# A change to a kernel

A Trainium2 kernel in Tile for eight cores. Each change is traced through the code before it is run; then its result is given, and at the end why.

## The inputs

From the reference program:

~~~python
D_MODEL = 1024
BATCH = 1
SEQ = 1024
DEPTH = 1
CHUNK = 64
Q_BLOCK = 128
EPS = 1e-6
MLSTM_HEADS = 4
MLSTM_HD = D_MODEL // MLSTM_HEADS
MLSTM_W = MLSTM_HEADS * MLSTM_HD
CONV_K = 4
DIFF_HEADS = 8
DIFF_HD = D_MODEL // (2 * DIFF_HEADS)
DIFF_W = DIFF_HEADS * 2 * DIFF_HD
RET_HEADS = 4
RET_HD = D_MODEL // RET_HEADS
RET_W = RET_HEADS * RET_HD
FFN_HIDDEN = -(-8 * D_MODEL // (3 * 256)) * 256
IN_SIZES = (MLSTM_W, MLSTM_W, MLSTM_W, MLSTM_W, MLSTM_HEADS, MLSTM_HEADS,
            DIFF_W, DIFF_W, DIFF_W,
            RET_W, RET_W, RET_W, RET_W,
            3 * D_MODEL)
N_IN = sum(IN_SIZES)
kernel_name = "hybrid_mlstm_diffattn_retention_block"
_drawn_inputs = setup_float32
def setup_float32(seed: int = 0) -> dict:
    key = jax.random.key(0)
    ks = jax.random.split(key, 16)
    f32 = jnp.float32
    def nrm(kk, shape, scale):
        return jax.random.normal(kk, shape, f32) * scale
    x = nrm(ks[0], (BATCH, SEQ, D_MODEL), 1.0)
    norm_gains = 1.0 + nrm(ks[1], (DEPTH, 4, D_MODEL), 0.05)
    w_in = nrm(ks[2], (DEPTH, D_MODEL, N_IN), D_MODEL ** -0.5)
    mlstm_conv = nrm(ks[3], (DEPTH, CONV_K, 2 * MLSTM_W), CONV_K ** -0.5)
    f_bias = jnp.broadcast_to(jnp.linspace(3.0, 6.0, MLSTM_HEADS, dtype=f32), (DEPTH, MLSTM_HEADS))
    i_bias = jnp.zeros((DEPTH, MLSTM_HEADS), f32)
    mlstm_gate_bias = jnp.stack([i_bias, f_bias], axis=1) + nrm(ks[4], (DEPTH, 2, MLSTM_HEADS), 0.1)
    diff_lambda = nrm(ks[5], (DEPTH, 4, DIFF_HD), 0.1)
    diff_subln = 1.0 + nrm(ks[6], (DEPTH, 2 * DIFF_HD), 0.05)
    w_mlstm_out = nrm(ks[7], (DEPTH, MLSTM_W, D_MODEL), MLSTM_W ** -0.5)
    w_diff_out = nrm(ks[8], (DEPTH, DIFF_W, D_MODEL), DIFF_W ** -0.5)
    w_ret_out = nrm(ks[9], (DEPTH, RET_W, D_MODEL), RET_W ** -0.5)
    w_out = nrm(ks[10], (DEPTH, D_MODEL, D_MODEL), D_MODEL ** -0.5)
    w_ffn_in = nrm(ks[11], (DEPTH, D_MODEL, 2 * FFN_HIDDEN), D_MODEL ** -0.5)
    w_ffn_out = nrm(ks[12], (DEPTH, FFN_HIDDEN, D_MODEL), FFN_HIDDEN ** -0.5)
    return {"x": x, "norm_gains": norm_gains, "w_in": w_in, "mlstm_conv": mlstm_conv,
            "mlstm_gate_bias": mlstm_gate_bias, "diff_lambda": diff_lambda,
            "diff_subln": diff_subln, "w_mlstm_out": w_mlstm_out, "w_diff_out": w_diff_out,
            "w_ret_out": w_ret_out, "w_out": w_out, "w_ffn_in": w_ffn_in,
            "w_ffn_out": w_ffn_out}
def setup_float32(seed=0):
    import zlib
    import numpy as np
    out = dict(_drawn_inputs(seed))
    spreads = {}
    factors = {}
    for name, (base, spread) in spreads.items():
        noise = np.random.default_rng([zlib.crc32(name.encode()), seed]).standard_normal(out[name].shape)
        drawn = base * np.exp(spread * noise) if base else spread * noise
        out[name] = __import__('jax').numpy.asarray(drawn.astype(out[name].dtype))
    for name, factor in factors.items():
        out[name] = (out[name] * factor).astype(out[name].dtype)
    return out
def setup_inputs():
    return {k: jnp.asarray(v).astype(jnp.bfloat16) for k, v in setup_float32(0).items()}
~~~

## The kernel

This version passes the check below.

~~~python
from contextlib import ExitStack
import ml_dtypes
import numpy as np
import concourse.bass as bass
from concourse import mybir
from concourse.kernels.custom_comms.mesh import tile_mesh_alltoall_device
from concourse.libnrt import PhysicalAddress
from concourse.replica_groups import get_dma_mask_from_physical, logical_to_physical_core_id
F32 = mybir.dt.float32
BF16 = mybir.dt.bfloat16
ALU = mybir.AluOpType
ACT = mybir.ActivationFunctionType
AX = mybir.AxisListType
D = 1024
S = 1024
P = 128
KB = D // P
NT = S // P
HID = 2816
EPS = 1e-6
GROUPS = [list(range(8))]
LAM_INIT = 0.2
NSC = 16
RT = 2.0 ** -6 / (256.0 * EPS) ** 0.5
def input_shard_spec():
    return {}
def _tables():
    sc = np.zeros((8, P, NSC), np.float32)
    for c in range(8):
        m = c < 4
        sc[c, :, 0] = 1.0 if m else 0.0
        sc[c, :, 1] = 0.0 if m else 1.0
        sc[c, :, 2] = 0.0 if m else 20.0
        sc[c, :, 3] = 0.0 if m else 8.0 * RT
        sc[c, :, 4] = 8.0 * RT if m else 0.0
        gam = 1.0 - 2.0 ** (-5.0 - (c - 4))
        sc[c, :, 5] = 0.0 if m else np.log(gam / (1.0 - gam))
        sc[c, :, 6] = 0.5 if m else 0.0
        sc[c, :, 7] = 0.0 if m else 0.5
        sc[c, :, 8] = -np.log(16.0)
        sc[c, :, 9] = 2.0 ** -6 if m else 0.0
        sc[c, :, 10] = np.log(2.0 ** -12)
    pos = np.arange(S)
    ka = np.zeros((8, 64, S), np.float32)
    qa = np.zeros((8, 64, S), np.float32)
    bd = np.zeros((8, 2, P, P), np.float32)
    q = np.arange(P)[:, None]
    k = np.arange(P)[None, :]
    for c in range(8):
        s = 2.0 ** -(c + 1)
        ka[c, 0] = s * (pos // P) * P
        ka[c, 1] = s * (pos % P)
        ka[c, 2] = 1.0
        ka[c, 3] = 1.0
        ka[c, 32] = 1.0
        qa[c, 0] = 1.0
        qa[c, 1] = 1.0
        qa[c, 2] = -s * (pos // P) * P
        qa[c, 3] = -s * (pos % P)
        cor = np.where(k > q, -2.0 * s * (k - q), 0.0)
        cor = np.where((k // 64) <= (q // 64), cor, -1e30)
        bd[c, 0] = cor
        bd[c, 1] = cor.T
    bf = ml_dtypes.bfloat16
    return sc, ka.astype(bf), qa.astype(bf), bd.astype(bf), np.eye(P).astype(bf)
def kernel(tc, ins, outs):
    nc = tc.nc
    with ExitStack() as es:
        _emit(tc, nc, ins, outs[0], es)
def _emit(tc, nc, ins, out, es):
    sc_np, ka_np, qa_np, bd_np, id_np = _tables()
    sc_d = nc.inline_tensor(sc_np)
    ka_d = nc.inline_tensor(ka_np)
    qa_d = nc.inline_tensor(qa_np)
    bd_d = nc.inline_tensor(bd_np)
    id_d = nc.inline_tensor(id_np)
    x = ins["x"][0]
    gains = ins["norm_gains"][0]
    w_in = ins["w_in"][0]
    conv = ins["mlstm_conv"][0]
    gbias = ins["mlstm_gate_bias"][0]
    dlam = ins["diff_lambda"][0]
    subln = ins["diff_subln"]
    w_outs = [ins["w_mlstm_out"][0], ins["w_diff_out"][0], ins["w_ret_out"][0]]
    w_out = ins["w_out"][0]
    w_f1 = ins["w_ffn_in"][0]
    w_f2 = ins["w_ffn_out"][0]
    pid = nc.partition_id()
    half = pid // 4
    head = pid % 4
    const = es.enter_context(tc.sbuf_pool(name="const", bufs=1))
    mem = es.enter_context(tc.sbuf_pool(name="mem", bufs=1))
    work = es.enter_context(tc.sbuf_pool(name="work", bufs=2))
    psum = es.enter_context(tc.psum_pool(name="psum", bufs=1))
    def at(kb, shape, dt, name):
        return mem.tile(shape, dt, name=name, offset=int(kb * 1024))
    turn = {"a": 0, "b": 0, "c": 0}
    def bank(kind, first, count, banks):
        n = turn[kind]
        turn[kind] += 1
        return psum.tile([P, 512 * banks], F32, name=f"ps{kind}{n}", offset=2048 * (first + n % count * banks))
    def big():
        return bank("a", 0, 2, 2)
    def single():
        return bank("c", 0, 4, 1)
    def small():
        return bank("b", 4, 4, 1)
    eng = mybir.EngineType
    es.enter_context(tc.manual_schedule(engines={eng.PE, eng.SP}))
    def cols(dst, c0, n):
        nc.sync.dma_start(out=dst, in_=w_in[:, bass.ds(c0, n)].rearrange("(k p) n -> p k n", p=P))
    xts = []
    def load_x(t):
        xt = at(131 + 2 * t, [P, D], BF16, f"x{t}")
        nc.sync.dma_start(out=xt[:], in_=x[t * P:(t + 1) * P, :])
        xts.append(xt)
    for t in range(4):
        load_x(t)
    ident = const.tile([P, P], BF16, name="ident")
    nc.scalar.dma_start(out=ident[:], in_=id_d[:, :])
    gr = const.tile([32, P], BF16, name="gr")
    nc.scalar.dma_start(out=gr[:], in_=gains.rearrange("g (k p) -> (g k) p", p=P))
    wdk = at(88.75, [P, KB, 2, P], BF16, "wdk")
    cols(wdk[:, :, 1, :], pid * 128 + 5128, 128)
    cols(wdk[:, :, 0, :], pid * 128 + 4104, 128)
    for t in range(4, NT):
        load_x(t)
    wqk = at(24, [P, KB, 2, 256], BF16, "wqk")
    lbase = pid * 256 + half * 6152
    cols(wqk[:, :, 1, :], lbase + 1024, 256)
    sc = const.tile([P, NSC], F32, name="sc")
    nc.sync.dma_start(out=sc[:], in_=sc_d[bass.ds(pid, 1), :, :].rearrange("o p n -> p (o n)"))
    cvr = const.tile([8, 256], BF16, name="cvr")
    nc.sync.dma_start(out=cvr[0:4, :], in_=conv[:, bass.ds(head * 256, 256)])
    nc.sync.dma_start(out=cvr[4:8, :], in_=conv[:, bass.ds(head * 256 + 1024, 256)])
    kaug = [at(92.75 + 2 * c, [P, S], BF16, f"kaug{c}") for c in range(2)]
    qaug = [at(96.75 + 2 * c, [P, S], BF16, f"qaug{c}") for c in range(2)]
    for c in range(2):
        lo = 64 if c == 0 else 0
        nc.sync.dma_start(out=kaug[c][lo:lo + 64, :], in_=ka_d[bass.ds(pid, 1), :, :].rearrange("o r s -> (o r) s"))
        nc.sync.dma_start(out=qaug[c][lo:lo + 64, :], in_=qa_d[bass.ds(pid, 1), :, :].rearrange("o r s -> (o r) s"))
    bd = const.tile([P, 2, P], BF16, name="bd")
    nc.sync.dma_start(out=bd[:], in_=bd_d[bass.ds(pid, 1), :, :, :].rearrange("o c p n -> p (o c) n"))
    cols(wqk[:, :, 0, :], lbase, 256)
    wvg = at(80.5, [P, KB, 516], BF16, "wvg")
    for i in range(3):
        cols(wvg[:, :, i * P:(i + 1) * P], pid * 128 + 11272 + 1024 * i, 128)
    cols(wvg[:, :, 384:512], pid * 128 + 6152, 128)
    wg = const.tile([P, KB, 8], BF16, name="wg")
    nc.sync.dma_start(out=wg[:], in_=w_in[:, 4096:4104].rearrange("(k p) n -> p k n", p=P))
    gbt = const.tile([P, 8], BF16, name="gbt")
    nc.sync.dma_start(out=gbt[:], in_=gbias.rearrange("a o -> (a o)").partition_broadcast(P))
    wvo = at(32, [P, KB, 2, 256], BF16, "wvo")
    cols(wvo[:, :, 0, :], lbase + 2048, 256)
    cols(wvo[:, :, 1, :], lbase + 3072, 256)
    lamt = const.tile([P, 4, 64], BF16, name="lamt")
    nc.sync.dma_start(out=lamt[:], in_=dlam.rearrange("a b -> (a b)").partition_broadcast(P))
    sub = const.tile([P, 1], BF16, name="sub")
    nc.sync.dma_start(out=sub[:], in_=subln.rearrange("o e -> e o"))
    slots = [0, 8, 16, 163, 24, 56, 64, 80.5, 32, 40, 48, 72, 155, 131, 139, 147]
    ring = []
    for b in (0, 2, 1):
        ring += [(w_outs[b], n * 512, 512) for n in range(2)]
    ring += [(w_out, n * 512, 512) for n in range(2)]
    for c0 in range(0, HID, 512):
        ring += [(w_f1, c0, min(512, HID - c0)), (w_f1, HID + c0, min(512, HID - c0))]
    nk2 = HID // P
    for k0 in range(0, nk2, 4):
        ring.append((None, k0, min(4, nk2 - k0)))
    wr = []
    def issue(upto):
        while len(wr) < min(upto, len(ring)):
            n = len(wr)
            w, c0, wd = ring[n]
            t = at(slots[n % len(slots)], [P, KB * 512], BF16, f"wr{n}")
            if w is None:
                v = t[:].rearrange("p (k n) -> p k n", n=1024)
                nc.sync.dma_start(out=v[:, 0:wd, :], in_=w_f2[c0 * P:(c0 + wd) * P, :].rearrange("(k p) n -> p k n", p=P))
            else:
                v = t[:].rearrange("p (k n) -> p k n", n=512)
                nc.sync.dma_start(out=v[:, :, 0:wd], in_=w[:, c0:c0 + wd].rearrange("(k p) n -> p k n", p=P))
            wr.append(v)
    used = [0]
    def done(n):
        used[0] += n
        if used[0] > 2:
            issue(len(slots) + used[0])
    issue(4)
    g1b = const.tile([P, D], BF16, name="g1b")
    nc.sync.dma_start(out=g1b[:], in_=gains[1, :].partition_broadcast(P))
    g3b = const.tile([P, D], BF16, name="g3b")
    nc.sync.dma_start(out=g3b[:], in_=gains[3, :].partition_broadcast(P))
    xo = const.tile([P, D], BF16, name="xo")
    nc.sync.dma_start(out=xo[:], in_=x[bass.ds(pid * P, P), :])
    mhalf = const.tile([P, 8], F32, name="mhalf")
    ones = const.tile([P, P], F32, name="ones")
    tri = const.tile([P, P], F32, name="tri")
    idf = const.tile([P, P], F32, name="idf")
    vd = at(100.75, [P, NT, 132], BF16, "vd")
    nm = at(102.875, [P, NT, P], BF16, "nm")
    gT = const.tile([P, 32], F32, name="gT")
    hT = at(40, [P, KB, S], BF16, "hT")
    ss = const.tile([P, NT], F32, name="ss")
    def rsqrt(dst, src, scale, eps_):
        n = src.shape[-1]
        nc.vector.tensor_scalar(dst, src, scale, eps_, ALU.mult, ALU.add)
        nc.gpsimd.tensor_tensor(dst, dst, mhalf[:, 0:n], ALU.pow)
    CUT = 528
    ssv = const.tile([P, NT], F32, name="ssv")
    diag = at(70, [P, NT, P], BF16, "diag")
    def sq(t):
        jk = at(60 + 2 * (t % 4), [P, D], BF16, f"junk{t}")
        nc.scalar.activation(jk[:, CUT:D], xts[t][:, CUT:D], ACT.Square, scale=D ** -0.5, accum_out=ss[:, t:t + 1])
        nc.vector.tensor_tensor_reduce(
            out=jk[:, 0:CUT], in0=xts[t][:, 0:CUT], in1=xts[t][:, 0:CUT], scale=1.0 / D, scalar=EPS,
            op0=ALU.mult, op1=ALU.add, accum_out=ssv[:, t:t + 1])
    def norm_x(a, e):
        nc.gpsimd.tensor_add(ss[:, a:e], ss[:, a:e], ssv[:, a:e])
        nc.gpsimd.tensor_tensor(ss[:, a:e], ss[:, a:e], mhalf[:, 0:e - a], ALU.pow)
    def diag_x(t, on_act=False):
        if on_act:
            nc.scalar.mul(diag[:, t, :], ident[:], ss[:, t:t + 1])
        else:
            nc.vector.tensor_scalar(diag[:, t, :], ident[:], ss[:, t:t + 1], None, ALU.mult)
    def tr_x(g):
        for k in range(KB):
            ps = small()
            for j in range(4):
                t = g * 4 + j
                nc.tensor.matmul(ps[:, j * P:(j + 1) * P], xts[t][:, k * P:(k + 1) * P], diag[:, t, :], start=True, stop=True)
            dst = hT[:, k, g * 512:(g + 1) * 512]
            if k % 2 == 1:
                nc.scalar.mul(dst, ps[:], gT[:, k:k + 1])
            else:
                nc.vector.tensor_scalar(dst, ps[:], gT[:, k:k + 1], None, ALU.mult)
    def proj_half(ps, w, n):
        for k in range(KB):
            nc.tensor.matmul(ps, w(k), hT[:, k, n * 512:(n + 1) * 512], start=(k == 0), stop=(k == KB - 1))
    def diff_qk(n, which):
        sl_ = slice(n * 512, (n + 1) * 512)
        ps = small()
        proj_half(ps[:], lambda k: wdk[:, k, which, :], n)
        if which == 1:
            nc.scalar.copy(kaug[0][0:64, sl_], ps[0:64, :])
            nc.vector.tensor_copy(kaug[1][64:128, sl_], ps[64:128, :])
        else:
            nc.scalar.mul(qaug[0][0:64, sl_], ps[0:64, :], 0.125)
            nc.vector.tensor_scalar(qaug[1][64:128, sl_], ps[64:128, :], 0.125, None, ALU.mult)
    def warm(n, w, r):
        ps = small()
        for _ in range(n):
            nc.tensor.matmul(ps[:, 0:512], w, r, start=True, stop=True)
    with tc.manual_schedule(engines={eng.Activation, eng.DVE, eng.Pool}):
        nc.gpsimd.memset(mhalf[:], -0.5)
        nc.gpsimd.memset(nm[:], 0.0)
        nc.gpsimd.memset(ones[:], 1.0)
        nc.gpsimd.memset(vd[:, :, 128:132], 1.0)
        nc.gpsimd.affine_select(out=tri[:], in_=ones[:], pattern=[[1, P]], compare_op=ALU.is_ge,
                                fill=0.0, base=0, channel_multiplier=-1)
        nc.gpsimd.tensor_copy(idf[:], ident[:])
        gps = small()
        gpsb = gps[:].bitcast(BF16)
        warm(5, nm[:, 0, :], nm[:, 0:4, :].rearrange("p a b -> p (a b)"))
        nc.tensor.transpose(gpsb[:, 0:32], gr[:], ident[0:32, 0:32])
        warm(7, nm[:, 0, :], nm[:, 0:4, :].rearrange("p a b -> p (a b)"))
        sq(0)
        sq(1)
        sq(2)
        norm_x(0, 3)
        sq(3)
        norm_x(3, 4)
        nc.vector.tensor_copy(gT[:], gpsb[:, 0:32])
        for t in range(4):
            diag_x(t, t == 2)
        tr_x(0)
        sq(4)
        sq(5)
        diff_qk(0, 1)
        sq(6)
        sq(7)
        norm_x(4, 8)
        diff_qk(0, 0)
        for t in range(4, 8):
            diag_x(t)
    gi = const.tile([P, NT, 2], F32, name="gi")
    bias = const.tile([P, 2], F32, name="bias")
    lf = const.tile([P, NT], F32, name="lf")
    lt = const.tile([P, NT], F32, name="lt")
    pre = const.tile([P, NT + 1], F32, name="pre")
    Fc = const.tile([P, NT], F32, name="Fc")
    uc = const.tile([P, NT], F32, name="uc")
    ub = const.tile([P, NT], F32, name="ub")
    mc = const.tile([P, NT], F32, name="mc")
    enm = const.tile([P, NT], F32, name="enm")
    c8 = const.tile([NT, P], F32, name="c8")
    pm = const.tile([P, NT + 1], F32, name="pm")
    tl = const.tile([P, NT], F32, name="tl")
    Mb = at(121, [P, S], F32, "Mb")
    one = ones[:, 0:1]
    nc.gpsimd.tensor_copy(wvg[:, :, 512:513], wg[:, :, bass.ds(head, 1)])
    nc.gpsimd.tensor_copy(wvg[:, :, 513:514], wg[:, :, bass.ds(head + 4, 1)])
    for i in range(2):
        nc.gpsimd.tensor_copy(bias[:, i:i + 1], gbt[:, bass.ds(head + 4 * i, 1)])
    nc.gpsimd.tensor_scalar(bias[:], bias[:], sc[:, 0:1], None, ALU.mult)
    nc.gpsimd.tensor_add(bias[:, 1:2], bias[:, 1:2], sc[:, 5:6])
    nc.gpsimd.memset(pre[:, 0:1], 0.0)
    nc.gpsimd.memset(pm[:, 0:1], 0.0)
    rows = {}
    def row_a():
        nc.vector.tensor_scalar(lf[:], gi[:, :, 1], sc[:, 0:1], bias[:, 1:2], ALU.mult, ALU.add)
        nc.scalar.activation(lt[:], lf[:], ACT.Abs)
        nc.scalar.activation(lt[:], lt[:], ACT.Exp, scale=-1.0)
        nc.scalar.activation(lt[:], lt[:], ACT.Ln, bias=1.0)
        nc.vector.scalar_tensor_tensor(out=lf[:], in0=lf[:], scalar=0.0, in1=lt[:], op0=ALU.min, op1=ALU.subtract)
        nc.vector.tensor_tensor_scan(out=pre[:, 1:NT + 1], data0=one.to_broadcast([P, NT]), data1=lf[:], initial=0.0,
                                     op0=ALU.mult, op1=ALU.add)
        nc.vector.tensor_scalar(uc[:], gi[:, :, 0], sc[:, 0:1], bias[:, 0:1], ALU.mult, ALU.add)
    def row_b():
        ps = small()
        nc.tensor.matmul(ps[:, 0:NT], tri[:], lf[:], start=True, stop=False)
        nc.tensor.matmul(ps[:, 0:NT], ones[:], pre[:, 0:NT], start=False, stop=True)
        nc.vector.tensor_sub(uc[:], uc[:], ps[:, 0:NT])
        nc.vector.tensor_copy(Fc[:], ps[:, 0:NT])
    def row_c():
        ps = small()
        nc.tensor.matmul(ps[0:NT, 0:P], uc[:], idf[:], start=True, stop=True)
        nc.vector.tensor_tensor_scan(out=c8[:], data0=one[0:NT].to_broadcast([NT, P]), data1=ps[0:NT, 0:P], initial=0.0,
                                     op0=ALU.mult, op1=ALU.max)
        nc.vector.tensor_scalar(ub[:], uc[:], -float(np.log(16.0)), None, ALU.add)
    c3 = const.tile([72, P], BF16, name="c3")
    id3 = const.tile([72, NT], BF16, name="id3")
    cr = const.tile([NT, P], F32, name="cr")
    nc.gpsimd.memset(c3[:], 0.0)
    nc.gpsimd.tensor_add(id3[:], ident[0:72, 0:8], ident[0:72, 32:40])
    nc.gpsimd.tensor_add(id3[:], id3[:], ident[0:72, 64:72])
    def row_split():
        nc.vector.tensor_copy(c3[0:8, :], c8[:])
        nc.vector.tensor_sub(cr[:], c8[:], c3[0:8, :])
        nc.vector.tensor_copy(c3[32:40, :], cr[:])
        nc.vector.tensor_copy(c3b[:], cr[:])
        nc.vector.tensor_sub(cr[:], cr[:], c3b[:])
        nc.vector.tensor_copy(c3[64:72, :], cr[:])
    c3b = const.tile([NT, P], BF16, name="c3b")
    def row_d():
        mb = [small(), small()]
        for j in range(NT):
            nc.tensor.matmul(mb[j // 4][:, j % 4 * P:(j % 4 + 1) * P], id3[:, j:j + 1].to_broadcast([72, P]), c3[:], start=True, stop=True)
        ps = small()
        nc.tensor.matmul(ps[:, 0:NT], c8[:], idf[0:NT, 0:NT], start=True, stop=True)
        mv = [m[:].rearrange("p (j n) -> p j n", n=P) for m in mb]
        for n in range(2):
            nc.vector.tensor_copy(tl[:, n * 4:n * 4 + 4], mv[n][:, :, P - 1])
        nc.vector.tensor_tensor_scan(out=pm[:, 1:NT + 1], data0=tl[:], data1=tl[:], initial=0.0, op0=ALU.max, op1=ALU.max)
        for n in range(2):
            nc.vector.tensor_tensor(Mb[:, n * 512:(n + 1) * 512].rearrange("p (j n) -> p j n", n=P), mv[n],
                                    pm[:, n * 4:n * 4 + 4].unsqueeze(2).to_broadcast([P, 4, P]), ALU.max)
        nc.vector.tensor_tensor(mc[:], ps[:, 0:NT], pm[:, 0:NT], ALU.max)
        nc.vector.tensor_add(mc[:], mc[:], Fc[:])
        nc.scalar.activation(enm[:], mc[:], ACT.Exp, scale=-2.0, bias=sc[:, 10:11])
    taps = const.tile([P, 2, 2, 4], F32, name="taps")
    cps = small()
    cpsb = cps[:].bitcast(BF16)
    for h in range(2):
        nc.tensor.transpose(cpsb[:, h * 8:(h + 1) * 8], cvr[:, h * P:(h + 1) * P], ident[0:8, 0:8])
    nc.vector.tensor_scalar(taps[:].rearrange("p a b c -> p (a b c)"), cpsb[:, 0:16], sc[:, 6:7], None, ALU.mult)
    nc.vector.tensor_scalar(taps[:, :, :, 3], taps[:, :, :, 3], sc[:, 7:8], None, ALU.add)
    lp = const.tile([P, 2, 64], F32, name="lp")
    nc.gpsimd.tensor_mul(lp[:], lamt[:, 0:4:2, :], lamt[:, 1:4:2, :])
    ls = const.tile([P, 2], F32, name="ls")
    nc.vector.reduce_sum(ls[:], lp[:], AX.X)
    nc.scalar.activation(ls[:], ls[:], ACT.Exp)
    nlam = const.tile([P, 1], F32, name="nlam")
    nc.vector.tensor_scalar(nlam[:], ls[:, 1:2], ls[:, 0:1], -LAM_INIT, ALU.subtract, ALU.add)
    sub8 = const.tile([P, 1], F32, name="sub8")
    nc.vector.tensor_scalar(sub8[:], sub[:], 1.0 - LAM_INIT, None, ALU.mult)
    lin = {}
    def lin_qk(b, h, ns=(0, 1)):
        if 0 in ns:
            raw = at(72 + 2.25 * h, [P, S + 4], BF16, f"raw{b}{h}")
            nc.gpsimd.memset(raw[:, 0:4], 0.0)
            lin[b, h] = raw, at(56 + 4 * h, [P, S], F32, f"acc{b}{h}")
        raw, acc = lin[b, h]
        for n in ns:
            ps = small()
            proj_half(ps[:], lambda k: wqk[:, k, b, h * P:(h + 1) * P], n)
            nc.scalar.copy(raw[:, 4 + n * 512:516 + n * 512], ps[:])
            nc.scalar.mul(acc[:, n * 512:(n + 1) * 512], ps[:], taps[:, h, b, 3:4])
        if 1 not in ns:
            return
        for j in range(3):
            nc.vector.scalar_tensor_tensor(out=acc[:], in0=raw[:, j + 1:j + 1 + S], scalar=taps[:, h, b, j:j + 1],
                                           in1=acc[:], op0=ALU.mult, op1=ALU.add)
        lin[b, h] = acc
    def lin_act(b, h):
        acc = lin[b, h]
        th = at(64 + 4 * h, [P, S], F32, f"th{b}{h}")
        nc.scalar.activation(th[:], acc[:], ACT.Tanh, scale=sc[:, 0:1], bias=sc[:, 2:3])
        dst = at(104.875 + 4 * b + 2 * h, [P, S], BF16, f"lin{b}{h}")
        nc.vector.scalar_tensor_tensor(out=dst[:], in0=th[:], scalar=1.0, in1=acc[:], op0=ALU.add, op1=ALU.mult)
        lin[b, h] = dst
    tgs = at(156, [P, NT, 384], BF16, "tgs")
    def vd_gates(t):
        pg, pv = small(), small()
        for k in range(KB):
            h = hT[:, k, t * P:(t + 1) * P]
            nc.tensor.matmul(pg[:, 0:384], h, wvg[:, k, 0:384], start=(k == 0), stop=(k == KB - 1))
            nc.tensor.matmul(pv[:, 0:130], h, wvg[:, k, 384:514], start=(k == 0), stop=(k == KB - 1))
        nc.vector.tensor_copy(vd[:, t, 0:P], pv[:, 0:128])
        nc.vector.tensor_copy(gi[:, t, :], pv[:, 128:130])
        nc.scalar.activation(tgs[:, t, :], pg[:, 0:384], ACT.Tanh, scale=0.5)
    vl = at(112.875, [P, NT, 260], BF16, "vl")
    nc.vector.tensor_copy(vl[:, :, 256:257], sc[:, 9:10].to_broadcast([P, NT, 1]))
    og = at(117, [P, NT, 256], BF16, "og")
    vops = {}
    def lin_vo_half(t, g):
        if g == 0:
            vops[t] = small()
        ps = vops[t]
        for k in range(g * 4, g * 4 + 4):
            nc.tensor.matmul(ps[:], hT[:, k, t * P:(t + 1) * P], wvo[:, k, :, :].rearrange("p a b -> p (a b)"),
                             start=(k == 0), stop=(k == KB - 1))
        if g == 0:
            return
        nc.scalar.copy(vl[:, t, 0:256], ps[:, 0:256])
        tz = at(76.5 + t % 2, [P, 256], F32, f"tz{t}")
        nc.scalar.activation(tz[:], ps[:, 256:512], ACT.Tanh, scale=0.5)
        zz = at(78.5 + t % 2, [P, 256], F32, f"zz{t}")
        nc.vector.tensor_scalar(zz[:], ps[:, 256:512], sc[:, 3:4], sc[:, 4:5], ALU.mult, ALU.add)
        nc.vector.scalar_tensor_tensor(out=og[:, t, :], in0=tz[:], scalar=1.0, in1=zz[:], op0=ALU.add, op1=ALU.mult)
    mrow = [96, 32]
    def row_max(i, c):
        ps = big()
        w = (i + 1) * P
        for n in range(0, w, 512):
            e = min(n + 512, w)
            last = e == w
            nc.tensor.matmul(ps[:, n:e], qaug[c][:, i * P:(i + 1) * P], kaug[c][:, n:e], start=True, stop=not last)
            if last:
                nc.tensor.matmul(ps[:, i * P:w], ident[:], bd[:, 0, :], start=False, stop=True)
        nc.vector.tensor_reduce(nm[:, i, mrow[c]:mrow[c] + 1], ps[:, 0:w], AX.X, ALU.max, negate=True)
    def max_rows(g):
        ps = small()
        for j in range(4):
            nc.tensor.matmul(ps[:, j * P:(j + 1) * P], nm[:, g * 4 + j, :], ident[:], start=True, stop=True)
        nc.vector.tensor_copy(qaug[0][96:97, g * 512:(g + 1) * 512], ps[96:97, :])
        nc.scalar.copy(qaug[1][32:33, g * 512:(g + 1) * 512], ps[32:33, :])
    def chunks(j):
        a = j * P
        r = []
        while a < S:
            e = min(S, (a // 512 + 1) * 512)
            r.append((a, e))
            a = e
        return r
    poff = [0.25 * sum(NT - i for i in range(j)) for j in range(NT)]
    pd = [[None] * NT, [None] * NT]
    pl = [None] * NT
    late = [False]
    def score_bank(j):
        if j < 4:
            return big(), 0
        return (single() if late[0] else small()), 512
    def diff_scores(j, c):
        ps, o = score_bank(j)
        for a, e in chunks(j):
            first = a == j * P
            nc.tensor.matmul(ps[:, a - o:e - o], kaug[c][:, j * P:(j + 1) * P], qaug[c][:, a:e], start=True, stop=not first)
            if first:
                nc.tensor.matmul(ps[:, a - o:a - o + P], ident[:], bd[:, 1, :], start=False, stop=True)
        pd[c][j] = at(131 + 9 * c + poff[j], [P, S - j * P], BF16, f"pd{c}_{j}")
        nc.scalar.activation(pd[c][j][:], ps[:, j * P - o:S - o], ACT.Exp)
    def lin_scores(j):
        ps, o = score_bank(j)
        for a, e in chunks(j):
            for h in range(2):
                nc.tensor.matmul(ps[:, a - o:e - o], lin[1, h][:, j * P:(j + 1) * P], lin[0, h][:, a:e], start=(h == 0), stop=(h == 1))
        wt = at(158 + 2 * (j % 2), [P, S], BF16, f"wt{j}")
        dg = work.tile([P, P], F32, name="dg")
        nc.vector.tensor_scalar(dg[:], Mb[:, j * P:(j + 1) * P], uc[:, j:j + 1], 0.0, ALU.subtract, ALU.max)
        nc.scalar.activation(dg[:], dg[:], ACT.Exp, scale=-1.0, bias=sc[:, 8:9])
        nc.gpsimd.affine_select(out=wt[:, j * P:(j + 1) * P], in_=dg[:], pattern=[[1, P]], compare_op=ALU.is_ge,
                                fill=0.0, base=0, channel_multiplier=-1)
        if j < NT - 1:
            nc.scalar.activation(wt[:, (j + 1) * P:S], Mb[:, (j + 1) * P:S], ACT.Exp, scale=-1.0, bias=ub[:, j:j + 1])
        pl[j] = at(149 + poff[j], [P, S - j * P], BF16, f"pl{j}")
        nc.vector.tensor_mul(pl[j][:], ps[:, j * P - o:S - o], wt[:, j * P:S])
    sd = at(125, [P, NT, P], BF16, "sd")
    oa = at(88.75, [P, NT, P], F32, "oa")
    so_d = const.tile([P, NT], F32, name="so_d")
    dparts = {}
    def diff_values(i):
        ps = single()
        for c in range(2):
            for j in range(i + 1):
                nc.tensor.matmul(ps[:, c * 256:c * 256 + 129], pd[c][j][:, (i - j) * P:(i - j + 1) * P], vd[:, j, 0:129],
                                 start=(j == 0), stop=(j == i))
        rr = work.tile([P, 2], F32, name=f"rr{i % 2}")
        nc.vector.reciprocal(rr[:], ps[:, 0:512].rearrange("p (c n) -> p c n", c=2)[:, :, 128])
        o1 = work.tile([P, P], F32, name=f"o1{i % 2}")
        nc.vector.tensor_scalar(rr[:, 1:2], rr[:, 1:2], nlam[:], None, ALU.mult)
        nc.scalar.mul(o1[:], ps[:, 256:384], rr[:, 1:2])
        dparts[i] = (ps, rr, o1)
    def diff_fin(i):
        ps, rr, o1 = dparts[i]
        nc.vector.scalar_tensor_tensor(out=oa[:, i, :], in0=ps[:, 0:128], scalar=rr[:, 0:1], in1=o1[:], op0=ALU.mult, op1=ALU.add)
        jk = work.tile([P, P], BF16, name="jk2")
        nc.scalar.activation(jk[:], oa[:, i, :], ACT.Square, accum_out=so_d[:, i:i + 1])
    hds = [None] * 4
    def diff_norm(g):
        s2 = slice(g * 2, g * 2 + 2)
        rsqrt(so_d[:, s2], so_d[:, s2], 1.0 / P, EPS)
    def diff_scale(g):
        hd = work.tile([P, 2, P], BF16, name=f"hd{g % 2}")
        for d in range(2):
            nc.scalar.mul(hd[:, d, :], oa[:, g * 2 + d, :], so_d[:, g * 2 + d:g * 2 + d + 1])
        hds[g] = hd
    def diff_transpose(g):
        tp = single()
        tpb = tp[:].bitcast(BF16)
        for j in range(2):
            nc.tensor.transpose(tpb[:, j * P:(j + 1) * P], hds[g][:, j, :], ident[:])
        nc.vector.tensor_scalar(sd[:, g * 2:g * 2 + 2, :].rearrange("p a b -> p (a b)"), tpb[:, 0:256], sub8[:], None, ALU.mult)
    sl = at(127, [P, NT, 256], BF16, "sl")
    hms = [None] * NT
    parts = {}
    def lin_values(i):
        ps = small()
        for j in range(i + 1):
            nc.tensor.matmul(ps[:, 0:257], pl[j][:, (i - j) * P:(i - j + 1) * P], vl[:, j, 0:257],
                             start=(j == 0), stop=(j == i))
        dn = work.tile([P, 1], F32, name="dn")
        nc.vector.tensor_scalar(dn[:], ps[:, 256:257], ps[:, 256:257], enm[:, i:i + 1], ALU.mult, ALU.max)
        jk = work.tile([P, 256], BF16, name="jk3")
        so = work.tile([P, 1], F32, name=f"so2{i % 2}")
        nc.scalar.activation(jk[:], ps[:, 0:256], ACT.Square, scale=RT, accum_out=so[:])
        nc.gpsimd.tensor_add(so[:], so[:], dn[:])
        nc.gpsimd.tensor_tensor(so[:], so[:], mhalf[:, 0:1], ALU.pow)
        parts[i] = (ps, so)
    def lin_fin(i):
        ps, so = parts[i]
        hm = const.tile([P, 256], BF16, name=f"hm{i % 4}")
        nc.vector.scalar_tensor_tensor(out=hm[:], in0=ps[:, 0:256], scalar=so[:], in1=og[:, i, :], op0=ALU.mult, op1=ALU.mult)
        hms[i] = hm
    def lin_transpose(i):
        tp = single()
        tpb = tp[:].bitcast(BF16)
        for d in range(2):
            for h in range(2):
                o = (d * 2 + h) * P
                nc.tensor.transpose(tpb[:, o:o + P], hms[i + d][:, h * P:(h + 1) * P], ident[:])
        nc.scalar.copy(sl[:, i:i + 2, :].rearrange("p a b -> p (a b)"), tpb[:, 0:512])
    rd = const.tile([P, 8, P], BF16, name="rd")
    rl = const.tile([P, 8, 256], BF16, name="rl")
    tgr = const.tile([P, 8, 384], BF16, name="tgr")
    gate = const.tile([1, 8], BF16, name="gate")
    if True:
        lin_qk(1, 0, (0,))
        with tc.manual_schedule(engines={eng.Activation, eng.DVE}):
            tr_x(1)
        diff_qk(1, 1)
        diff_qk(1, 0)
        lin_qk(1, 0, (1,))
        vd_gates(0)
        lin_act(1, 0)
        row_max(0, 0)
        vd_gates(1)
        row_max(0, 1)
        lin_qk(1, 1)
        row_max(1, 0)
        vd_gates(2)
        lin_act(1, 1)
        row_max(1, 1)
        vd_gates(3)
        row_max(2, 0)
        row_max(2, 1)
        lin_qk(0, 0)
        row_max(3, 0)
        vd_gates(4)
        lin_act(0, 0)
        row_max(3, 1)
        vd_gates(5)
        row_max(4, 0)
        lin_qk(0, 1)
        issue(5)
        max_rows(0)
        row_max(4, 1)
        vd_gates(6)
        lin_act(0, 1)
        row_max(5, 0)
        vd_gates(7)
        row_a()
        tile_mesh_alltoall_device(tc, tgr[:], tgs[:], replica_groups=GROUPS)
        issue(8)
        row_max(5, 1)
        lin_vo_half(0, 0)
        row_max(6, 0)
        lin_vo_half(0, 1)
        row_max(6, 1)
        lin_vo_half(1, 0)
        row_max(7, 0)
        lin_vo_half(1, 1)
        row_max(7, 1)
        row_b()
        lin_vo_half(2, 0)
        max_rows(1)
        lin_vo_half(2, 1)
        row_c()
        row_split()
        lin_vo_half(3, 0)
        diff_scores(0, 0)
        row_d()
        lin_vo_half(3, 1)
        diff_scores(0, 1)
        for t in range(4, 8):
            if t > 4:
                lin_scores(2 * (t - 5) + 1)
            lin_vo_half(t, 0)
            diff_scores(t - 3, 0)
            diff_scores(t - 3, 1)
            lin_vo_half(t, 1)
            lin_scores(2 * (t - 4))
        lin_scores(7)
        issue(12)
        late[0] = True
        hs = ExitStack()
        heads = hs.enter_context(tc.collective(replica_groups=GROUPS, shared_outs=[rl[:], rd[:]], sems=2))
        A2A = "R P S F -> S P R F"
        hs.enter_context(tc.manual_schedule(engines={eng.Activation, eng.DVE, eng.Pool}))
        lin_values(0)
        diff_scores(5, 0)
        diff_scores(5, 1)
        lin_values(1)
        diff_scores(6, 0)
        diff_scores(6, 1)
        lin_values(2)
        lin_fin(0)
        diff_scores(7, 0)
        diff_scores(7, 1)
        lin_values(3)
        lin_fin(1)
        diff_values(0)
        lin_values(4)
        lin_fin(2)
        lin_transpose(0)
        diff_fin(0)
        lin_values(5)
        lin_fin(3)
        diff_values(1)
        lin_values(6)
        lin_fin(4)
        diff_fin(1)
        lin_transpose(2)
        lin_values(7)
        lin_fin(5)
        diff_values(2)
        lin_transpose(4)
        lin_fin(6)
        diff_fin(2)
        diff_values(3)
        lin_fin(7)
        diff_values(4)
        lin_transpose(6)
        heads.remote_dma_broadcast_einops(rl[:], sl[:], remote_sem=heads.sems[0], rearrange=A2A)
        diff_norm(0)
        diff_fin(3)
        diff_norm(1)
        diff_scale(0)
        diff_fin(4)
        diff_values(5)
        diff_scale(1)
        diff_fin(5)
        diff_norm(2)
        diff_values(6)
        diff_transpose(0)
        diff_fin(6)
        diff_values(7)
        diff_transpose(1)
        diff_scale(2)
        diff_fin(7)
        diff_norm(3)
        heads.wait_inc(heads.sems[0], 16, acquire=[rl[:]])
        nc.sync.dma_start(out=gate[:], in_=rl[0:1, 0, 0:8])
        issue(13)
        diff_scale(3)
        yb = at(92.75, [P, 3, D], BF16, "yb")
        yT = at(98.75, [P, KB, P], BF16, "yT")
        def branch(b, lhs, w0, between=None):
            for n in range(2):
                w = wr[w0 + n]
                ps = small()
                for k in range(KB):
                    if between and (n, k) in between:
                        between[n, k]()
                    nc.tensor.matmul(ps[:], lhs(k), w[:, k, :], start=(k == 0), stop=(k == KB - 1))
                done(1)
                nc.vector.scalar_tensor_tensor(
                    out=yb[:, b, n * 512:(n + 1) * 512].rearrange("p (c n) -> p c n", n=P),
                    in0=tgr[:, n * 4:n * 4 + 4, b * P:(b + 1) * P], scalar=1.0,
                    in1=ps[:].rearrange("p (c n) -> p c n", n=P), op0=ALU.add, op1=ALU.mult)
                if b == 2:
                    c = slice(n * 512, (n + 1) * 512)
                    nc.vector.tensor_add(yb[:, 0, c], yb[:, 0, c], yb[:, 2, c])
        def diff_end():
            diff_transpose(3)
            heads.remote_dma_broadcast_einops(rd[:], sd[:], remote_sem=heads.sems[1], rearrange=A2A)
            heads.wait_inc(heads.sems[1], 16, acquire=[rd[:]])
            nc.sync.dma_start(out=gate[:], in_=rd[0:1, 0, 0:8])
            issue(len(slots) + used[0])
        branch(0, lambda k: rl[:, k // 2, (k % 2) * P:(k % 2 + 1) * P], 0, {(1, 0): lambda: diff_transpose(2)})
        branch(2, lambda k: rl[:, 4 + k // 2, (k % 2) * P:(k % 2 + 1) * P], 2, {(0, 1): diff_end})
        hs.close()
        branch(1, lambda k: rd[:, k, :], 4)
        for n in range(2):
            ps = small()
            for kk in range(4):
                k = n * 4 + kk
                for m, b in enumerate((0, 1)):
                    nc.tensor.matmul(ps[:, kk * P:(kk + 1) * P], yb[:, b, k * P:(k + 1) * P], ident[:], start=(m == 0), stop=(m == 1))
            f = nc.scalar.mul if n == 0 else nc.vector.tensor_scalar_mul
            f(yT[:, n * 4:(n + 1) * 4, :].rearrange("p a b -> p (a b)"), ps[:], 0.5)
        njk = [0]
        def sumsq(dst, src, eng):
            njk[0] += 1
            jk = at(100.75 + njk[0] % 4, [P, 512], BF16, f"jks{njk[0]}")[:, 0:src.shape[-1]]
            if eng == 0:
                nc.scalar.activation(jk, src, ACT.Square, accum_out=dst)
            else:
                nc.vector.tensor_tensor_reduce(out=jk, in0=src, in1=src, scale=1.0, scalar=0.0, op0=ALU.mult, op1=ALU.add, accum_out=dst)
        def rstd(parts, name):
            r = work.tile([P, 1], F32, name=name)
            nc.vector.tensor_scalar(r[:], parts[:, 0:1], 1.0 / D, EPS, ALU.mult, ALU.add)
            for i in range(1, parts.shape[-1]):
                nc.vector.tensor_scalar(r[:], parts[:, i:i + 1], 1.0 / D, r[:], ALU.mult, ALU.add)
            nc.gpsimd.tensor_tensor(r[:], r[:], mhalf[:, 0:1], ALU.pow)
            return r
        x1 = at(104.875, [P, D], F32, "x1o")
        h2T = at(110.875, [P, KB, P], BF16, "h2To")
        yg = at(118.5, [P, D], BF16, "ygo")
        dr = at(120.5, [P, P], BF16, "dr")
        s1 = work.tile([P, 2], F32, name="s1")
        s2 = work.tile([P, 2], F32, name="s2")
        yps = []
        order = es.enter_context(ExitStack())
        order.enter_context(tc.manual_schedule(engines={eng.Activation, eng.DVE, eng.Pool}))
        for n in range(2):
            w = wr[6 + n]
            ps = small()
            yps.append(ps)
            for k in range(KB):
                nc.tensor.matmul(ps[:], yT[:, k, :], w[:, k, :], start=(k == 0), stop=(k == KB - 1))
            done(1)
            sumsq(s1[:, n:n + 1], ps[:], 0)
            if n == 0:
                nc.vector.tensor_mul(yg[:, 0:512], ps[:], g1b[:, 0:512])
        r1 = rstd(s1, "r1")
        nc.vector.tensor_mul(yg[:, 512:1024], yps[1][:], g1b[:, 512:1024])
        nc.vector.tensor_scalar(dr[:], ident[:], r1[:], None, ALU.mult)
        xps = [small(), small()]
        for k in range(KB):
            nc.tensor.matmul(xps[k // 4][:, k % 4 * P:(k % 4 + 1) * P], xo[:, k * P:(k + 1) * P], ident[:], start=(k % 4 == 0), stop=False,
                             skip_group_check=True)
        warm(3, ident[:], g1b[:, 0:512])
        for n in range(2):
            for kk in range(4):
                k = n * 4 + kk
                nc.tensor.matmul(xps[n][:, kk * P:(kk + 1) * P], yg[:, k * P:(k + 1) * P], dr[:], start=False, stop=(kk == 3),
                                 skip_group_check=True)
        nc.vector.tensor_mul(h2T[:, 0:4, :], xps[0][:].rearrange("p (k n) -> p k n", n=P),
                             gT[:, 16:20].unsqueeze(2).to_broadcast([P, 4, P]))
        for kk in range(4):
            nc.scalar.mul(h2T[:, 4 + kk, :], xps[1][:, kk * P:(kk + 1) * P], gT[:, 20 + kk:21 + kk])
        for n in range(2):
            c = slice(n * 512, (n + 1) * 512)
            nc.vector.scalar_tensor_tensor(out=x1[:, c], in0=yg[:, c], scalar=r1[:], in1=xo[:, c], op0=ALU.mult, op1=ALU.add)
            sumsq(s2[:, n:n + 1], x1[:, c], 0)
        r2 = rstd(s2, "r2")
        r2h = work.tile([P, 1], F32, name="r2h")
        nc.vector.tensor_scalar(r2h[:], r2[:], 0.5, None, ALU.mult)
        r2q = work.tile([P, 1], F32, name="r2q")
        nc.vector.tensor_mul(r2q[:], r2h[:], r2[:])
        order.close()
        fT = at(112.875, [P, nk2, P], BF16, "fTo")
        pend = []
        def ffn_transpose(bank=small):
            f, k0, nb = pend.pop(0)
            tp = bank()
            tpb = tp[:].bitcast(BF16)
            for j in range(nb):
                nc.tensor.transpose(tpb[:, j * P:(j + 1) * P], f[:, j * P:(j + 1) * P], ident[:])
            nc.scalar.copy(fT[:, k0:k0 + nb, :].rearrange("p a b -> p (a b)"), tpb[:, 0:nb * P])
        c0 = 0
        while c0 < HID:
            n = min(512, HID - c0)
            ib_ = c0 // 512
            wa, wu = wr[8 + 2 * ib_], wr[9 + 2 * ib_]
            ps = big()
            if c0 == 0:
                warm(3, ident[:], g1b[:, 0:512])
            for k in range(KB):
                nc.tensor.matmul(ps[:, 0:n], h2T[:, k, :], wa[:, k, 0:n], start=(k == 0), stop=(k == KB - 1))
            for k in range(KB):
                if k == 4 and pend and c0 + 512 < HID:
                    ffn_transpose()
                nc.tensor.matmul(ps[:, 512:512 + n], h2T[:, k, :], wu[:, k, 0:n], start=(k == 0), stop=(k == KB - 1))
            done(2)
            th = at(124.5 + 2 * (ib_ % 2), [P, 512], F32, f"fth{ib_}")
            nc.scalar.activation(th[:, 0:n], ps[:, 0:n], ACT.Tanh, scale=r2h[:])
            nc.vector.scalar_tensor_tensor(out=th[:, 0:n], in0=th[:, 0:n], scalar=1.0, in1=ps[:, 0:n], op0=ALU.add, op1=ALU.mult)
            f = at(128.5 + ib_ % 2, [P, 512], BF16, f"ff{ib_}")
            nc.vector.scalar_tensor_tensor(out=f[:, 0:n], in0=th[:, 0:n], scalar=r2q[:], in1=ps[:, 512:512 + n], op0=ALU.mult, op1=ALU.mult)
            pend.append((f, c0 // P, n // P))
            c0 += n
        w2 = wr[20:26]
        res = at(122.5, [P, D], BF16, "reso")
        s3 = work.tile([P, 3], F32, name="s3")
        fg = at(92.75, [P, D], F32, "fgo")
        cuts = [(0, 512), (512, 768), (768, 1024)]
        ffps = [small() for _ in cuts]
        def f2(n, k0, k1):
            a, e = cuts[n]
            for k in range(k0, k1):
                nc.tensor.matmul(ffps[n][:, 0:e - a], fT[:, k, :], w2[k // 4][:, k % 4, a:e], start=(k == 0), stop=(k == nk2 - 1))
        f2(0, 0, 8)
        ffn_transpose(single)
        f2(0, 8, 16)
        f2(1, 0, 8)
        f2(0, 16, 20)
        ffn_transpose(single)
        f2(1, 8, 16)
        f2(0, 20, nk2)
        f2(1, 16, nk2)
        f2(2, 0, nk2)
        def scaled(n):
            a, e = cuts[n]
            nc.vector.tensor_mul(fg[:, a:e], ffps[n][:, 0:e - a], g3b[:, a:e])
        for n, (a, e) in enumerate(cuts):
            sumsq(s3[:, n:n + 1], ffps[n][:, 0:e - a], 0)
            if n < 2:
                scaled(n)
        r3 = rstd(s3, "r3")
        scaled(2)
        for n in range(2):
            c = slice(n * 512, (n + 1) * 512)
            nc.vector.scalar_tensor_tensor(out=res[:, c], in0=fg[:, c], scalar=r3[:], in1=x1[:, c], op0=ALU.mult, op1=ALU.add)
    halves = [slice(n * 512, (n + 1) * 512) for n in range(2)]
    ev0 = [at(r, [P, 512], BF16, f"every{r}") for r in range(7)]
    ev1 = [at(7, [P, 3, 512], BF16, "every7"), at(10, [P, 4, 512], BF16, "every8")]
    order = (1, 2, 4, 5, 6, 3, 7)
    def land(r, n):
        if n == 0:
            return ev0[r - 1][:]
        return ev1[0][:, r - 1, :] if r < 4 else ev1[1][:, r - 4, :]
    with tc.collective(replica_groups=GROUPS, shared_outs=[e[:] for e in ev0 + ev1], sems=14) as cc:
        for arm in tc.SwitchCoreId([eng.Pool]):
            rank = arm.logical % 8
            first = arm.logical - rank
            core = [logical_to_physical_core_id(first + r, arm.node_id_4, trn_type="TRN2") for r in range(8)]
            assert core[rank] == arm.pa.phys, (core, rank, arm.pa.phys)
            mask = [get_dma_mask_from_physical(core[r], core[0]) for r in range(8)]
            if rank == 0:
                cc.wait_entry_barrier(synchronizes=[e[:] for e in ev0 + ev1])
                for n in range(2):
                    for r in order if n == 0 else range(1, 8):
                        cc.wait_inc(cc.sems[2 * r - 2 + n], mask[r].bit_count(), acquire=[land(r, n)])
            else:
                to = PhysicalAddress.from_phys(core[0], node_id=arm.node_id_4)
                for n in range(2):
                    cc.remote_dma(land(rank, n), res[:, halves[n]], remote_sem=cc.sems[2 * rank - 2 + n], pid=to.pnc,
                                  routing_id=to.rid, dma_engine_mask=mask[rank])
    with tc.If(pid == 0):
        nc.sync.dma_start(out=out[0, 0:P, halves[0]], in_=res[:, halves[0]])
        for i, r in enumerate(order):
            e = nc.scalar if i % 2 == 0 else nc.sync
            e.dma_start(out=out[0, r * P:(r + 1) * P, halves[0]], in_=land(r, 0))
        nc.sync.dma_start(out=out[0, 0:P, halves[1]], in_=res[:, halves[1]])
        nc.scalar.dma_start(out=out[0, P:4 * P, halves[1]].rearrange("(r p) f -> p r f", p=P), in_=ev1[0][:])
        nc.sync.dma_start(out=out[0, 4 * P:S, halves[1]].rearrange("(r p) f -> p r f", p=P), in_=ev1[1][:])
~~~

## The check

Each version is built for the chip and then run in the instruction-level simulator with its race detector on. The run must end, and the outputs must be finite and agree with the reference within bounds. A version can fail by a data race, a semaphore race, a deadlock, NaN or inf, wrong values, a read of memory that it has not written, or a refusal by the build. The simulator fills memory that was never written with NaN and refuses most reads of bytes that still belong to an earlier tile. Tile gives a tile its slot at its first write; tiles of one tag take their slots in the order in which the code first writes them, while other ready work may be reordered; a deadlock over slots is found when the kernel is built.

## Change 1, to the kernel above

~~~diff
--- before.py
+++ after.py
@@ -273,15 +273,13 @@
         for t in range(4):
             diag_x(t, t == 2)
         tr_x(0)
-        sq(4)
-        sq(5)
+        for t in range(4, 8):
+            sq(t)
+        norm_x(4, 8)
         diff_qk(0, 1)
-        sq(6)
-        sq(7)
-        norm_x(4, 8)
-        diff_qk(0, 0)
         for t in range(4, 8):
             diag_x(t)
+        diff_qk(0, 0)
     gi = const.tile([P, NT, 2], F32, name="gi")
     bias = const.tile([P, 2], F32, name="bias")
     lf = const.tile([P, NT], F32, name="lf")
@@ -374,17 +372,22 @@
     sub8 = const.tile([P, 1], F32, name="sub8")
     nc.vector.tensor_scalar(sub8[:], sub[:], 1.0 - LAM_INIT, None, ALU.mult)
     lin = {}
-    def lin_qk(b, h, ns=(0, 1)):
+    def lin_qk(b, h, ns=(0, 1), defer=None):
         if 0 in ns:
             raw = at(72 + 2.25 * h, [P, S + 4], BF16, f"raw{b}{h}")
             nc.gpsimd.memset(raw[:, 0:4], 0.0)
             lin[b, h] = raw, at(56 + 4 * h, [P, S], F32, f"acc{b}{h}")
         raw, acc = lin[b, h]
         for n in ns:
-            ps = small()
-            proj_half(ps[:], lambda k: wqk[:, k, b, h * P:(h + 1) * P], n)
-            nc.scalar.copy(raw[:, 4 + n * 512:516 + n * 512], ps[:])
-            nc.scalar.mul(acc[:, n * 512:(n + 1) * 512], ps[:], taps[:, h, b, 3:4])
+            ps = (big() if len(ns) == 1 and n == 0 else small())[:, 0:512]
+            proj_half(ps, lambda k: wqk[:, k, b, h * P:(h + 1) * P], n)
+            def store(n=n, ps=ps):
+                nc.scalar.copy(raw[:, 4 + n * 512:516 + n * 512], ps)
+                nc.scalar.mul(acc[:, n * 512:(n + 1) * 512], ps, taps[:, h, b, 3:4])
+            if defer is not None:
+                defer.append(store)
+            else:
+                store()
         if 1 not in ns:
             return
         for j in range(3):
@@ -554,9 +557,11 @@
     tgr = const.tile([P, 8, 384], BF16, name="tgr")
     gate = const.tile([1, 8], BF16, name="gate")
     if True:
-        lin_qk(1, 0, (0,))
+        later = []
+        lin_qk(1, 0, (0,), later)
         with tc.manual_schedule(engines={eng.Activation, eng.DVE}):
             tr_x(1)
+        later.pop()()
         diff_qk(1, 1)
         diff_qk(1, 0)
         lin_qk(1, 0, (1,))
@@ -585,32 +590,32 @@
         max_rows(0)
         row_max(4, 1)
         vd_gates(6)
-        lin_act(0, 1)
         row_max(5, 0)
         vd_gates(7)
         row_a()
         tile_mesh_alltoall_device(tc, tgr[:], tgs[:], replica_groups=GROUPS)
-        issue(8)
         row_max(5, 1)
         lin_vo_half(0, 0)
         row_max(6, 0)
         lin_vo_half(0, 1)
+        lin_act(0, 1)
+        issue(8)
         row_max(6, 1)
         lin_vo_half(1, 0)
         row_max(7, 0)
+        row_b()
         lin_vo_half(1, 1)
         row_max(7, 1)
-        row_b()
         lin_vo_half(2, 0)
+        row_c()
+        row_split()
         max_rows(1)
         lin_vo_half(2, 1)
-        row_c()
-        row_split()
-        lin_vo_half(3, 0)
         diff_scores(0, 0)
         row_d()
+        lin_vo_half(3, 0)
+        diff_scores(0, 1)
         lin_vo_half(3, 1)
-        diff_scores(0, 1)
         for t in range(4, 8):
             if t > 4:
                 lin_scores(2 * (t - 5) + 1)
~~~

### Trace

1. Hunks in order.
 - Hunk 1: inside the block ordering Activation, DVE and Pool, `sq(4..7)` and `norm_x(4, 8)` come before `diff_qk(0, 1)`, and `diag_x(4..7)` before `diff_qk(0, 0)`. Touches junk tiles, `ss`, `ssv`, `diag`, two `small()` banks.
 - Hunk 2: `lin_qk` gains `defer`. Its PSUM operand becomes a 512-column slice, from `big()` for `ns=(0,)`. The two evacuations become a closure `store`.
 - Hunk 3: `later` holds the store of `lin_qk(1, 0, (0,))` until `tr_x(1)` has been emitted.
 - Hunk 4: `lin_act(0, 1)` and `issue(8)` move after `lin_vo_half(0, 1)`. `row_b`, `row_c`, `row_split`, `max_rows(1)`, `row_d` and `diff_scores(0, 1)` change places with the halves of `lin_vo_half`.

2. Hunk 1, data. Does `norm_x(4, 8)` have its sums? It adds `ss[:, 4:8]` and `ssv[:, 4:8]`, and the four `sq` calls that write those columns stand above it. `diag_x(t)` reads `ss[:, t:t + 1]` after the power. Junk tiles sit at 60 + 2*(t%4): junk4 at 60 follows junk0, junk7 at 66 follows junk3, one write pair each and no later reader. The values are unchanged.

3. Hunk 1, order cycles. DVE now goes: even evacuations of `tr_x(0)`, four squares, the kaug copy, four diags, the qaug scaling. The diags wait on Pool, which waits on the squares, which wait on x4..x7 loaded by SP. SP's queue up to `issue(4)` writes places no earlier tile holds: 0, 8, 16 and 163 for the ring, and 163 lies past `tgs`, which ends at 162. So SP waits on none of these engines. PE runs `diff_qk(0, 1)` and `diff_qk(0, 0)` into two fresh small tiles. The DVE diags wait for nothing on PE. With the diags ahead of the second evacuation, the diags that PE's later `tr_x(1)` needs are already issued. The waiting chain has no loop.

4. Hunk 2, the operand. `(big() ...)[:, 0:512]` is an access pattern of [128, 512] FP32, exactly one 2 KiB bank, and the first big is number 0 at banks 0-1. `proj_half(ps, ...)` passes it straight to `matmul`, as the old `ps[:]` did. The PSUM page limits a matmul output to one bank, and this fits. `start` on k = 0 clears only bank 0, where no other group is open.

5. The closure. `def store(n=n, ps=ps)` binds n and ps at definition, while `raw` and `acc` are locals of that one call. For `ns=(0,)` the function returns at `if 1 not in ns` with one entry in `later`, and `later.pop()()` runs it. Then `lin_qk(1, 0, (1,))` takes `raw, acc` from `lin[1, 0]`, picks `small()` since n is 1, stores at once and runs the three taps. Is columns 0..511 of `acc` written before the taps read it? The store is emitted after `tr_x(1)` and before that second call, so the tracker sees the write first. `raw[:, 0:4]` is still memset at the first call. The other three `lin_qk` calls have len 2 and no defer, so they use `small()` and store immediately.

6. Do the bytes of a late first write collide? `acc10` covers 56..60; `hT` ends at 56 and junk starts at 60. `raw10` covers 72..74.26; `diag` ends at 72. Neither has an earlier tenant, so the later slot claim disturbs nothing.

7. Is `taps` ready for the deferred multiply? It is written from `cps` well above. Bank turns: gps 0, warm 1 and 2, `tr_x(0)` 3..10, `diff_qk` 11 and 12, `cps` 13 on bank 5. `tr_x(1)` now takes 14..21, so number 17 waits for the two taps operations, or rather for the one reading `cpsb`. That instruction was emitted before the ordered block and needs only the DMA of `sc` and the transpose. No instruction of `tr_x(1)` stands in its way as a producer.

8. Parity. The extra big shifts all later bigs: `row_max(0, 0)` gets banks 2-3 and `row_max(0, 1)` banks 0-1, the latter waiting for the deferred store. That store needs only ACT, taps and a finished matmul, and it precedes `row_max` in the code. One small fewer shifts every later small by one, which leaves later distances alike. The singles share banks 0-3 with earlier bigs; whichever parity holds, the readers of `diff_scores(3, 0)` and `diff_scores(3, 1)`, the last bigs before them, were emitted before `late[0] = True`. In the FFN tail, the first `ffn_transpose(single)` may meet the last big pair and wait for chunk 5's gating, which does not wait on that transpose.

9. Hunk 4, `issue(8)`. It loads slots 5, 6, 7: bytes 56..64, 64..72, 80.5..88.5. Who still owns them? `acc01` is at 60..64 and `th01` at 68..72, both touched in `lin_act(0, 1)`. If the load preceded that call, the bytes would be taken while still wanted. The new text is `lin_act(0, 1)` and then `issue(8)`, so the owners' last accesses come first. `wvg` at 80.5 ends with `vd_gates(7)`, also above.

10. `lin_vo_half(0, 1)` now precedes `lin_act(0, 1)` and writes tz0 at 76.5..77.5 and zz0 at 78.5..79.5. `raw01` ends at 74.25 + 2.01 = 76.26, so no bytes are shared. `lin01`, at 106.875, is first read by `lin_scores(0)` in the t = 4 trip, far below.

11. Small tiles held open by `vops`. t = 1: one small (`row_b`) between its halves. t = 2: `row_c` and `max_rows(1)`, two between. t = 3: only `diff_scores(0, 1)`, a big; the three of `row_d` come before it. At most three live of four banks, so no allocation waits on its own later half. At t = 7, `diff_scores(4, 0)` and `(4, 1)` add two. The ring suffices.

12. Row chain order. `row_a` after `vd_gates(7)`; `row_b` uses `lf`, `pre`; `row_c` uses `uc` after the subtraction; `row_split` reads `c8`; `row_d` reads `c3`, `c8`, `Fc`. All in producer order. `max_rows(1)` follows `row_max(7, 1)`, and `diff_scores(0, 0)` follows `max_rows(1)`, so row 96 of `qaug[0]` and row 32 of `qaug[1]` are filled first. `pl` and `wt0` at 158 follow the exchange that reads `tgs`. Tile's dependency tracking supplies the waits. The body of `tile_mesh_alltoall_device` is not printed; its place relative to `row_a` and `tgs` is unchanged.

13. Weighing. No fault follows from the printed lines. The riskiest new access is the ring load into 56..72 beside the moved `lin_act(0, 1)`, closed by `issue(8)` standing right after it; next is the deferred `store`, closed by `later.pop()()` ahead of `lin_qk(1, 0, (1,))`. A pass is expected, with residual doubt over the builder's handling of the mixed ordered blocks.

Verdict before the run: it passes the check (chance of passing: 88 in 100).

### Result

The version passed the check.

## Why change 1 passed

A near version deadlocked:

~~~text
concourse.bass_interp.DeadlockException: Deadlock detected!
Tile wr5_827 (needed by I-828, InstDMACopy from kernel.py::181) is waiting for a slot of tag 'offset=57344 bytes=8192 bufs=1 align_bytes=32' of pool 'mem' (bufs=1); live tiles on the bytes of that tag's free slots: acc01_726.
Tile dg_1113 (needed by I-1114, InstTensorScalarPtr from kernel.py::482) is waiting for a slot of tag 'dg' (without tag= or offset=, a tile's tag is its name) of pool 'work' (bufs=2); all of that tag's slots are held by dg_1062, dg_1075.
[cut]
~~~

From that version to this one:

~~~diff
--- before.py
+++ after.py
@@ -595,5 +595,4 @@
         row_a()
         tile_mesh_alltoall_device(tc, tgr[:], tgs[:], replica_groups=GROUPS)
-        issue(8)
         row_max(5, 1)
         lin_vo_half(0, 0)
@@ -601,4 +600,5 @@
         lin_vo_half(0, 1)
         lin_act(0, 1)
+        issue(8)
         row_max(6, 1)
         lin_vo_half(1, 0)
~~~

The riskiest move is `lin_act(0, 1)`, which now stands after `lin_vo_half(0, 1)`. `issue(8)` loads wr5, wr6 and wr7 at 56, 64 and 80.5 KiB, 8 KiB each. wr5 (56 to 64) covers acc01 (60 to 64); wr6 (64 to 72) covers th01 (68 to 72). In the code, acc01's last readers are the tanh and the multiply in `lin_act(0, 1)`. This version keeps that call directly above `issue(8)`, so both owners finish before the loads claim their bytes. The original kernel was protected likewise: its `lin_act(0, 1)` stood before `issue(8)`.

The near version differs only in putting `issue(8)` ahead of that call. Its message names wr5 waiting at offset 57344 (56 KiB) for the live acc01. The likely cycle: wr5 waits for `lin_act(0, 1)`; that call needs th01's bytes, claimed in code order by wr6; wr6 stands behind wr5 on SP, whose order `manual_schedule` fixes. The wr6 and th01 link is not in the printed part. The dg wait is likely a consequence, but the cut message does not show how. The rule comes from code and message: a tile at overlapping bytes waits for the earlier tile's last accessor. The deadlock was found at build, so no program reached a chip.

The trace in hindsight. The forecast was right, and step 9 decided it: it asked who owned bytes 56..72 and closed on the new order of `lin_act(0, 1)` and `issue(8)`. Its words "taken while still wanted" miss the form of the failure; the near version's loads wait, and the build deadlocks.

Step 6 is false where "`raw10` covers 72..74.26": the tile is 1028 BF16 values, 2056 bytes, so it ends near 74.01. Its conclusion stands.

Step 1 is false in listing `max_rows(1)` among the calls that change places with the halves: it stays between the halves of t = 2 and changes places with `row_c` and `row_split`. The list omits `diff_scores(0, 0)`, which now stands before `lin_vo_half(3, 0)`. In step 3, "The DVE diags wait for nothing on PE" holds only for their data: the kaug copy ahead of them in DVE's order reads the result of `diff_qk(0, 1)`. That needs only `tr_x(0)`, so there is still no loop.

Step 8's "may meet the last big pair" can be counted, and it does not: the first `ffn_transpose(single)` is single number 22, on bank 2, and the pair on banks 2-3 is chunk 4's (big number 33), while chunk 5 (number 34) is on banks 0-1. That transpose reads chunk 4's gated result anyway, so the conclusion stands.

Step 12 left the body of `tile_mesh_alltoall_device` open, as not printed. The pass settles the doubt of step 13 about mixed ordered blocks, for this build and simulator only.

To carry over. When a change moves the last use of a fixed-offset tile, or a queue-ordered load that reuses its bytes, check that every use of the old tile, and every scratch tile that use needs there, stands before the load in the code, or else waits for nothing that stands behind the load.
